# Start-up order of the input layer norm: the vector-row loads move from the sync queue to the scalar queue, the bias-row load comes later, and norm, scale and split steps are interleaved differently on ScalarE and VectorE

A Trainium2 kernel in raw Bass, reviewed for correctness before it was run.

## The reference

~~~python
import jax, jax.numpy as jnp
from jax import lax
import numpy as np
D_MODEL = 1024
BATCH = 1
SEQ = 1024
DEPTH = 1
POOL_WINDOWS = (2, 4, 8, 16)
POOL_GROUPS = len(POOL_WINDOWS)
POOL_GROUP_DIM = D_MODEL // 8
POOL_WIDTH = POOL_GROUPS * POOL_GROUP_DIM
SGU_CHUNK = 128
SGU_HEADS = 8
SGU_WIDTH = D_MODEL
SGU_HEAD_DIM = SGU_WIDTH // SGU_HEADS
N_BRANCHES = 2
IN_WIDTH = POOL_WIDTH + 2 * SGU_WIDTH + N_BRANCHES * D_MODEL
SPLITS = (POOL_WIDTH,
          POOL_WIDTH + SGU_WIDTH,
          POOL_WIDTH + 2 * SGU_WIDTH,
          POOL_WIDTH + 2 * SGU_WIDTH + D_MODEL)
N_EXPERTS = 16
CAPACITY_FACTOR = 2
D_EXPERT = 2 * D_MODEL
ALPHA = (2 * DEPTH) ** 0.25
BETA = (8 * DEPTH) ** -0.25
LN_EPS = 1e-5
kernel_name = "hybrid_pool_sgu_ec_moe_deepnorm"
def layer_norm(x, g, b):
    xf = x.astype(jnp.float32)
    mu = jnp.mean(xf, axis=-1, keepdims=True)
    xc = xf - mu
    var = jnp.mean(xc * xc, axis=-1, keepdims=True)
    return (xc * lax.rsqrt(var + LN_EPS) * g + b).astype(x.dtype)
def multiscale_pool(a):
    S = a.shape[1]
    af = a.astype(jnp.float32)
    cs = jnp.concatenate([jnp.zeros_like(af[:, :1]), jnp.cumsum(af, axis=1)], axis=1)
    t = jnp.arange(S)
    outs = []
    for g, w in enumerate(POOL_WINDOWS):
        lo = jnp.clip(t - w // 2, 0, S)
        hi = jnp.clip(t + w // 2, 0, S)
        sl = slice(g * POOL_GROUP_DIM, (g + 1) * POOL_GROUP_DIM)
        csg = cs[:, :, sl]
        count = (hi - lo).astype(jnp.float32)[None, :, None]
        outs.append((csg[:, hi] - csg[:, lo]) / count - af[:, :, sl])
    return jnp.concatenate(outs, axis=-1).astype(a.dtype)
def spatial_gating(u, v, ln_g, ln_b, w_s, b_s):
    B, S, _ = v.shape
    v = layer_norm(v, ln_g, ln_b)
    vc = v.reshape(B, S // SGU_CHUNK, SGU_CHUNK, SGU_HEADS, SGU_HEAD_DIM)
    mixed = jnp.einsum('hpq,bcqhd->bcphd', w_s, vc) + b_s.T[None, None, :, :, None]
    return u * mixed.reshape(B, S, SGU_WIDTH)
def hybrid_mixer(h, w_in, b_in, pool_w, pool_scale, sgu_ln_g, sgu_ln_b, sgu_w, sgu_b, p_a, p_b, w_out):
    B, S, _ = h.shape
    proj = h @ w_in + b_in
    a, u, v, ga, gb = jnp.split(proj, SPLITS, axis=-1)
    pa = multiscale_pool(a).reshape(B, S, POOL_GROUPS, POOL_GROUP_DIM)
    ya = jnp.einsum('bsgc,gcd->bsgd', pa, pool_w).reshape(B, S, POOL_WIDTH) * pool_scale
    yb = spatial_gating(jax.nn.gelu(u), jax.nn.gelu(v), sgu_ln_g, sgu_ln_b, sgu_w, sgu_b)
    merged = jax.nn.sigmoid(ga) * (ya @ p_a) + jax.nn.sigmoid(gb) * (yb @ p_b)
    return merged @ w_out
def expert_choice_ffn(h, w_router, w_gate, w_up, w_down):
    B, S, D = h.shape
    cap = CAPACITY_FACTOR * S // N_EXPERTS
    affinity = jax.nn.softmax((h @ w_router).astype(jnp.float32), axis=-1)
    gates, idx = lax.top_k(jnp.swapaxes(affinity, 1, 2), cap)
    xe = jax.vmap(lambda hb, ib: hb[ib])(h, idx)
    hid = jax.nn.silu(jnp.einsum('becd,edf->becf', xe, w_gate)) * jnp.einsum('becd,edf->becf', xe, w_up)
    ye = jnp.einsum('becf,efd->becd', hid, w_down) * gates[..., None].astype(h.dtype)
    return jax.vmap(
        lambda yb, ib: jnp.zeros((S, D), yb.dtype).at[ib.reshape(-1)].add(yb.reshape(-1, D))
    )(ye, idx)
def setup_inputs(seed: int = 0) -> dict:
    key = jax.random.key(seed)
    ks = jax.random.split(key, 24)
    def nrm(k, shape, scale):
        return jax.random.normal(k, shape, jnp.float32) * scale
    L, D = DEPTH, D_MODEL
    return {
        "x": nrm(ks[0], (BATCH, SEQ, D), 1.0),
        "in_ln_g": 1.0 + nrm(ks[1], (D,), 0.01),
        "in_ln_b": nrm(ks[2], (D,), 0.01),
        "w_in": nrm(ks[3], (L, D, IN_WIDTH), D ** -0.5),
        "b_in": nrm(ks[4], (L, IN_WIDTH), 0.01),
        "pool_w": nrm(ks[5], (L, POOL_GROUPS, POOL_GROUP_DIM, POOL_GROUP_DIM), POOL_GROUP_DIM ** -0.5),
        "pool_scale": 1.0 + nrm(ks[6], (L, POOL_WIDTH), 0.1),
        "sgu_ln_g": 1.0 + nrm(ks[7], (L, SGU_WIDTH), 0.01),
        "sgu_ln_b": nrm(ks[8], (L, SGU_WIDTH), 0.01),
        "sgu_w": nrm(ks[9], (L, SGU_HEADS, SGU_CHUNK, SGU_CHUNK), 0.5 * SGU_CHUNK ** -0.5),
        "sgu_b": 1.0 + nrm(ks[10], (L, SGU_HEADS, SGU_CHUNK), 0.1),
        "p_a": nrm(ks[11], (L, POOL_WIDTH, D), BETA * POOL_WIDTH ** -0.5),
        "p_b": nrm(ks[12], (L, SGU_WIDTH, D), BETA * SGU_WIDTH ** -0.5),
        "w_out": nrm(ks[13], (L, D, D), BETA * D ** -0.5),
        "ln1_g": 1.0 + nrm(ks[14], (L, D), 0.01),
        "ln1_b": nrm(ks[15], (L, D), 0.01),
        "w_router": nrm(ks[16], (L, D, N_EXPERTS), D ** -0.5),
        "w_gate": nrm(ks[17], (L, N_EXPERTS, D, D_EXPERT), D ** -0.5),
        "w_up": nrm(ks[18], (L, N_EXPERTS, D, D_EXPERT), D ** -0.5),
        "w_down": nrm(ks[19], (L, N_EXPERTS, D_EXPERT, D), BETA * D_EXPERT ** -0.5),
        "ln2_g": 1.0 + nrm(ks[20], (L, D), 0.01),
        "ln2_b": nrm(ks[21], (L, D), 0.01),
    }
def reference(x, in_ln_g, in_ln_b, w_in, b_in, pool_w, pool_scale, sgu_ln_g, sgu_ln_b, sgu_w, sgu_b,
              p_a, p_b, w_out, ln1_g, ln1_b, w_router, w_gate, w_up, w_down, ln2_g, ln2_b):
    h = layer_norm(x, in_ln_g, in_ln_b)
    for l in range(DEPTH):
        mix = hybrid_mixer(h, w_in[l], b_in[l], pool_w[l], pool_scale[l], sgu_ln_g[l], sgu_ln_b[l],
                           sgu_w[l], sgu_b[l], p_a[l], p_b[l], w_out[l])
        h = layer_norm(ALPHA * h + mix, ln1_g[l], ln1_b[l])
        ffn = expert_choice_ffn(h, w_router[l], w_gate[l], w_up[l], w_down[l])
        h = layer_norm(ALPHA * h + ffn, ln2_g[l], ln2_b[l])
    return h
_drawn_inputs = setup_inputs
def setup_inputs(seed=0):
    import zlib
    import numpy as np
    out = dict(_drawn_inputs(seed))
    spreads = {}
    factors = {'in_ln_g': 4.703,
     'in_ln_b': 5.425,
     'b_in': 8.0,
     'pool_scale': 3.679,
     'sgu_ln_g': 8.0,
     'sgu_ln_b': 8.0,
     'sgu_b': 4.91,
     'ln1_g': 5.102,
     'ln1_b': 5.657,
     'ln2_g': 5.907,
     'ln2_b': 5.493}
    for name, (base, spread) in spreads.items():
        noise = np.random.default_rng([zlib.crc32(name.encode()), seed]).standard_normal(out[name].shape)
        drawn = base * np.exp(spread * noise) if base else spread * noise
        out[name] = __import__('jax').numpy.asarray(drawn.astype(out[name].dtype))
    for name, factor in factors.items():
        out[name] = (out[name] * factor).astype(out[name].dtype)
    return out
~~~

## The kernel before

This version passed the check below.

Parts that the change does not touch are left out, as marked.

~~~python
import concourse.bass as bass
from concourse import mybir
from contextlib import ExitStack
FP = mybir.dt.float32
FR = mybir.dt.float32r
U32 = mybir.dt.uint32
U8 = mybir.dt.uint8
ACT = mybir.ActivationFunctionType
ALU = mybir.AluOpType
AX = mybir.AxisListType
P = 128
D = 1024
S = 1024
KT = D // P
MT = S // P
HALF = 512
WINDOWS = (2, 4, 8, 16)
NG = len(WINDOWS)
PW = NG * P
NE = 16
CAP = 2 * S // NE
F = 2 * D
ALPHA = 2.0 ** 0.25
EPS = 1e-5
PAD = 8
PADW = S + 2 * PAD
BLO = 32
ROW = D + NE
C_A, C_U, C_V, C_GA, C_GB = 0, PW, PW + D, PW + 2 * D, PW + 3 * D
N_BIN = (PW + 4 * D) // P
COL_SCALE, COL_G, COL_B = N_BIN, N_BIN + NG, N_BIN + NG + KT
N_COLS = N_BIN + NG + 2 * KT
U_A, U_GA = 0, 4
U_PA = U_GA + 8
U_V = U_PA + 4
U_U = U_V + 16
U_GP = U_U + 8
U_WO = U_GP + 16
U_END = U_WO + KT
GB_PB = [(kind, n) for n in range(KT - 2) for kind in ("gb", "pb")] + [("gb", 6), ("gb", 7), ("pb", 6), ("pb", 7)]
EU = 24
NRAW = 12
NSPLIT = 3
def hybrid_moe_kernel(nc, x, in_ln_g, in_ln_b, w_in, b_in, pool_w, pool_scale, sgu_ln_g, sgu_ln_b,
# ... lines 45 to 47 left out
    with ctx:
        base = -(-nc.sbuf_base // 32) * 32
        arena = ctx.enter_context(nc.sbuf_tensor("arena", [P, (nc.sbuf_usable_end - base - 32) // 4], FP))
        R_AM = base
        R_HT = R_AM + 32768
        R_VH = R_HT + 65536
        R_VL = R_VH + 32768
        R_WR = R_VL + 32768
        R_WS = R_WR + 8192
        R_T = R_WS + 16384
        R_EX = R_T + 2 * PADW * 4
        R_SM = R_EX + 12288
# ... lines 60 to 70 left out
        def sem(name):
            return ctx.enter_context(nc.semaphore(name))
# ... lines 73 to 86 left out
        R_PA = R_VH + NG * PADW * 4
        g0 = at("g0", [P, D], R_PA)
        b0 = at("b0", [P, D], R_PA + 4096)
        vec_rows = at("vec_rows", [N_COLS, P], R_PA + 10240)
        ws_raw = at("ws_raw", [P, KT, P], R_VH)
        sb_row = at("sb_row", [P, KT, P], R_VH + 4096)
# ... lines 93 to 160 left out
        ps = [ctx.enter_context(nc.psum_tensor(f"ps{i}", [P, HALF], FP)) for i in range(8)]
        h0_dram = nc.dram_tensor("h0_rows", (S, D), FP, kind="Internal").ap()
        hx_dram = nc.dram_tensor("h1_rows", (S, ROW), FP, kind="Internal").ap()
        acc_dram = nc.dram_tensor("acc_rows", (S, D), FP, kind="Internal").ap()
        cs_dram = nc.dram_tensor("cs_rows", (NE, S), U8, kind="Internal").ap()
# ... lines 166 to 170 left out
        x_in = [sem(f"x_in{i}") for i in range(MT)]
        vec_in, ws_in, sb_in, g0_in, b0_in, pw_in, bv_in, ln1_in, ln2_in, rt_in = (
            sem(n) for n in ("vec_in", "ws_in", "sb_in", "g0_in", "b0_in", "pw_in", "bv_in", "ln1_in", "ln2_in", "rt_in"))
        h0_in = [sem(f"h0_in{i}") for i in range(MT)]
        fin_in = [sem(f"fin_in{i}") for i in range(MT)]
# ... lines 176 to 237 left out
        JOB = {name: q for q, name in enumerate(order)}
# ... lines 239 to 241 left out
        EJOB = {name: Q0 + c for c, name in enumerate(e_order)}
# ... lines 243 to 293 left out
            if k >= 5:
                wait_full(eng, ("pb", KT - 1, 1))
            elif k >= 3:
                wait_unit_used(eng, U_WO - 5 + k)
            elif k >= 0:
                eng.wait_ge(mg_lo_done, 2 * k + 2)
            elif i >= U_GA + 2:
                wait_unit_used(eng, i - 2)
        def raw_slot(u):
            return (u + 3) % NRAW
        def e_wait_used(eng, u, e):
            if u < 16 and u % 2:
                e_wait_full(eng, ("gu"[u // 2 % 2], u // 4), e)
            elif u == EU - 1:
                e_wait_full(eng, ("d", 1), e)
            else:
                eng.wait_ge(e_used, 15 * e + (u // 2 + 1 if u < 16 else u - 7))
        w_in_v = w_in[0].rearrange("(k p) n -> p k n", p=P)
        pa_v = p_a[0].rearrange("(k p) n -> p k n", p=P)
        pb_v = p_b[0].rearrange("(k p) n -> p k n", p=P)
        def unit_source(i):
            if i < U_GA:
                return w_in_v[:, :, C_A + P * i:C_A + P * i + P]
            if i < U_PA:
                return w_in_v[:, :, C_GA + P * (i - U_GA):C_GA + P * (i - U_GA) + P]
            if i < U_V:
                return pa_v[:, :, 2 * P * (i - U_PA):2 * P * (i - U_PA) + 2 * P]
            if i < U_U:
                return w_in_v[:, (i - U_V) % 8, C_V:C_V + D]
            if i < U_GP:
                return w_in_v[:, :, C_U + P * (i - U_U):C_U + P * (i - U_U) + P]
            if i < U_WO:
                kind, n = GB_PB[i - U_GP]
                v = pb_v if kind == "pb" else w_in_v[:, :, C_GB:C_GB + D]
                return v[:, :, P * n:P * n + P]
            k = i - U_WO
            return w_out[0, P * k:P * k + P, :]
        def as_source(t, i):
            if U_PA <= i < U_V:
                return t.rearrange("p (k n) -> p k n", n=2 * P)
            if U_V <= i < U_U or i >= U_WO:
                return t
            return t.rearrange("p (k n) -> p k n", n=P)
        wg_v = w_gate[0].rearrange("e (k p) f -> p e k f", p=P)
        wu_v = w_up[0].rearrange("e (k p) f -> p e k f", p=P)
        wd_v = w_down[0].rearrange("e (k p) n -> p e k n", p=P)
        def expert_source(u, e):
            if u < 16:
                j, half = divmod(u, 4)
                v = wu_v if half >= 2 else wg_v
                k = 4 * (half % 2)
                return v[:, bass.ds(e, 1), k:k + 4, HALF * j:HALF * j + HALF].rearrange("p a k f -> p (a k) f")
            k = 2 * (u - 16)
            return wd_v[:, bass.ds(e, 1), k:k + 2, :].rearrange("p a k f -> p (a k) f")
        def held(eng):
            eng.sem_inc(waits_held[eng.engine], 1)
        def flat(t):
            return t.rearrange("p a b -> p (a b)")
        block = ctx.enter_context(nc.Block())
        @block.sync
        def _(sp):
            vec = vec_rows
            sp.dma_start(vec[0:N_BIN, :], b_in[0].rearrange("(c p) -> c p", p=P)).then_inc(vec_in, 16)
            sp.dma_start(vec[COL_SCALE:COL_SCALE + NG, :], pool_scale[0].rearrange("(c p) -> c p", p=P)).then_inc(vec_in, 16)
            sp.dma_start(vec[COL_G:COL_G + KT, :], sgu_ln_g[0].rearrange("(c p) -> c p", p=P)).then_inc(vec_in, 16)
            sp.dma_start(vec[COL_B:COL_B + KT, :], sgu_ln_b[0].rearrange("(c p) -> c p", p=P)).then_inc(vec_in, 16)
            sp.dma_start(xr[:, 0, :], x[0, 0:P, :]).then_inc(x_in[0], 16)
            sp.dma_start(g0[:], in_ln_g.partition_broadcast(P)).then_inc(g0_in, 16)
            sp.dma_start(b0[:], in_ln_b.partition_broadcast(P)).then_inc(b0_in, 16)
            def load_unit(i):
                if i >= 2:
                    sp.wait_ge(w_lo_done, i - 1)
                sp.dma_start(as_source(wr[:, i % 2, :], i), unit_source(i)).then_inc(w_in_s[i % 2], 16)
            for m in range(1, MT):
                sp.dma_start(xr[:, m, :], x[0, P * m:P * m + P, :]).then_inc(x_in[m], 16)
                if m == 1:
                    load_unit(0)
                if m == 3:
                    load_unit(1)
            for i in range(2, U_END):
                load_unit(i)
                if i == 5:
                    for m in range(MT):
                        sp.wait_ge(affine_done, m + 1)
                        sp.dma_start(h0_dram[P * m:P * m + P, :], xr[:, m, :]).then_inc(h0_stored, 16)
            sp.wait_ge(mg_lo_done, KT)
            for u in range(NRAW + NSPLIT):
                if 1 <= u <= MT:
                    wait_full(sp, ("wo", max(u - 1, 1), 1))
                if u >= NRAW:
                    sp.wait_ge(e_lo_first, u - NRAW + 1)
                k = 4 if u < 16 else 2
                sp.dma_start(raw[:, raw_slot(u), :].rearrange("p (k f) -> p k f", k=k), expert_source(u, 0)).then_inc(raw_in[u % NRAW], 16)
            def load(u, e, g):
                sp.wait_ge(e_lo_done, g - NRAW + 1)
                held(sp)
                k = 4 if u < 16 else 2
                sp.dma_start(raw[:, raw_slot(u), :].rearrange("p (k f) -> p k f", k=k), expert_source(u, e)).then_inc(raw_in[u % NRAW], 16)
            with sp.Fori(0, NE - 1) as e:
                for u in range(NRAW + NSPLIT, EU):
                    load(u, e, EU * e + u)
                for u in range(NRAW + NSPLIT):
                    load(u, e + 1, EU * e + EU + u)
            for u in range(NRAW + NSPLIT, EU):
                load(u, NE - 1, EU * (NE - 1) + u)
            sp.wait_ge(scattered, 16 * NE)
            for m in range(MT):
                sp.dma_start(fin[:, m, :], acc_dram[P * m:P * m + P, :]).then_inc(fin_in[m], 16)
            for m in range(MT):
                if m < MT - 1:
                    sp.wait_ge(affine_done, MT + m + 1)
                else:
                    sp.wait_ge(affine_dve, MT + 1)
                sp.dma_start(out[0, P * m:P * m + P, :], fin[:, m, :]).then_inc(out_stored, 16)
            sp.wait_ge(out_stored, 16 * MT)
        @block.gpsimd
        def _(pool):
            steps = [0]
            def link(ins):
                steps[0] += 1
                ins.then_inc(pool_step, 1)
                pool.wait_ge(pool_step, steps[0])
            link(nc.gpsimd.memset(ident[:], 0.0))
            nc.gpsimd.affine_select(out=ident[:], in_=ident[:], compare_op=ALU.not_equal, fill=1.0, base=0,
                                    pattern=[[-1, P]], channel_multiplier=1).then_inc(ident_ok, 1)
            nc.gpsimd.memset(mhalf[:], -0.5).then_inc(consts, 1)
            nc.gpsimd.memset(ones[:], 1.0).then_inc(consts, 1)
            nc.gpsimd.iota(slot_no[:], [[0, 1]], base=0, channel_multiplier=1,
                           allow_small_or_imprecise_dtypes=True).then_inc(consts, 1)
            nc.gpsimd.memset(apad[:, :, 0:PAD], 0.0).then_inc(pad_done, 1)
            nc.gpsimd.memset(apad[:, :, PAD + S:PADW], 0.0).then_inc(pad_done, 1)
            def rsqrt(i):
                pool.wait_ge(stats_done, i + 1)
                nc.gpsimd.tensor_tensor(rstd[:, i % 2:i % 2 + 1], veps[:, i % 2:i % 2 + 1], mhalf[:], ALU.pow).then_inc(rstd_done, 1)
            def bias_add(t, b, n):
                pool.wait_ge(rs_done, n + 1)
                nc.gpsimd.tensor_tensor(t, t, b, ALU.add).then_inc(affine_done, 1)
            pool.wait_ge(consts, 3)
            rsqrt(0)
            pool.wait_ge(b0_in, 16)
            for m in range(MT):
                if m + 1 < MT:
                    rsqrt(m + 1)
                bias_add(xr[:, m, :], b0[:], m)
            wait_full(pool, "cols")
            pool.dma_start(pw_raw[:], pool_w[0].rearrange("g c d -> c g d")).then_inc(pw_in, 16)
# ... lines 440 to 448 left out
            pool.dma_start(sb_row[:].rearrange("p h q -> p (h q)"),
                           sgu_b[0].rearrange("h p -> (h p)").partition_broadcast(P)).then_inc(sb_in, 16)
            nc.gpsimd.memset(bv_raw[:], 0.0).then_inc(bvr_ok, 1)
            pool.wait_ge(bvr_ok, 1)
            for r in (0, BLO):
                pool.dma_start(bv_raw[r:r + 1, :], b_in[0:1, C_V:C_V + D]).then_inc(bv_in, 16)
            for m in range(MT):
                rsqrt(MT + m)
            wait_full(pool, ("pb", KT - 1, 1))
            pool.wait_ge(h0_stored, 16 * MT)
            pool.dma_start(g1[:], ln1_g[0].partition_broadcast(P)).then_inc(ln1_in, 16)
            pool.dma_start(b1[:], ln1_b[0].partition_broadcast(P)).then_inc(ln1_in, 16)
            pool.dma_start(w_rt[:], w_router[0].rearrange("(k p) e -> p k e", p=P)).then_inc(rt_in, 16)
            for m in range(MT):
# ... lines 463 to 475 left out
            def load_counts(e):
                pool.dma_start(csb[:], cs_dram[bass.ds(e, 1), :].rearrange("a s -> (a s)").partition_broadcast(P)).then_inc(csb_in, 16)
            def gather(e):
                pool.wait_ge(idx_done, e + 1)
                held(pool)
                nc.gpsimd.indirect_dma_start(out=xe[:], out_offset=None, in_=hx_dram[:, :],
                                             in_offset=bass.IndirectOffsetOnAxis(ap=idx_g[:], axis=0)).then_inc(gathered, 16)
            def keep_gates(e):
                pool.wait_ge(gathered, 16 * e + 16)
                pool.wait_ge(gate_s_done, e)
                held(pool)
                nc.gpsimd.tensor_copy(gate_g[:], xe[:, bass.ds(D + e, 1)]).then_inc(gate_done, 1)
            gather(0)
            pool.wait_ge(cs_stored, 16)
            load_counts(1)
            for i in range(2):
                pool.wait_ge(acc_stored[i], 16 * MT // 2)
            pool.dma_start(g2[:], ln2_g[0].partition_broadcast(P)).then_inc(ln2_in, 16)
            pool.dma_start(b2[:], ln2_b[0].partition_broadcast(P)).then_inc(ln2_in, 16)
            pool.wait_ge(gathered, 16)
            nc.gpsimd.tensor_copy(gate_g[:], xe[:, D:D + 1]).then_inc(gate_done, 1)
            def body(e, left, first=False):
                pool.wait_ge(gate_done, e + 1)
                if not first:
                    pool.wait_ge(idx_s_done, e)
                    held(pool)
                nc.gpsimd.tensor_copy(idx_m[:], idx_g[:]).then_inc(idx_m_done, 1)
                if left > 0:
                    gather(e + 1)
                if left > 1:
                    load_counts(e + 2)
                if not first:
                    pool.wait_ge(scattered, 16 * e)
                    pool.wait_ge(ye_done, 2 * e)
                pool.wait_ge(idx_m_done, e + 1)
                held(pool)
                nc.gpsimd.tensor_copy(gate_s[:], gate_g[:]).then_inc(gate_s_done, 1)
                nc.gpsimd.tensor_copy(idx_s[:], idx_m[:]).then_inc(idx_s_done, 1)
                if left > 0:
                    keep_gates(e + 1)
                pool.wait_ge(ye_done, 2 * e + 2)
                pool.wait_ge(idx_s_done, e + 1)
                held(pool)
                nc.gpsimd.indirect_dma_start(out=acc_dram[:, :], out_offset=bass.IndirectOffsetOnAxis(ap=idx_s[:], axis=0),
                                             in_=ye[:], in_offset=None, compute_op=ALU.add).then_inc(scattered, 16)
            body(0, NE - 1, first=True)
            with pool.Fori(1, NE - 2) as e:
                body(e, 2)
            body(NE - 2, 1)
            body(NE - 1, 0)
            pool.wait_ge(ln2_in, 32)
            rsqrt(3 * MT)
            for m in range(MT):
                if m + 1 < MT:
                    rsqrt(3 * MT + m + 1)
                if m < MT - 1:
                    bias_add(fin[:, m, :], b2[:], MT + m)
        @block.scalar
        def _(act):
            def w_hi(i):
                act.wait_ge(w_in_s[i % 2], 16 * (i // 2 + 1))
                wait_halves_free(act, i)
                nc.scalar.activation(halves(i)[0], wr[:, i % 2, :], ACT.Copy).then_inc(w_hi_done, 1)
            def rstd_part(t, i, n):
                act.wait_ge(norm_done, n + 1)
                act.wait_ge(rstd_done, i + 1)
                nc.scalar.activation(t, t, ACT.Copy, scale=rstd[:, i % 2:i % 2 + 1]).then_inc(rs_done, 1)
            wait_full(act, "cols")
            nc.scalar.activation(cols[:], bank("cols")[:, 0:N_COLS], ACT.Copy).then_inc(cols_done, 1)
            act.wait_ge(cols_done, 1)
            act.sem_inc(free("cols"), 1)
            def h_hi_part(m):
                for i in range(2):
                    wait_full(act, ("h", m, i))
                    nc.scalar.activation(hT_hi[:, 4 * i:4 * i + 4, P * m:P * m + P],
                                         bank(("h", m, i))[:].rearrange("p (k t) -> p k t", t=P), ACT.Copy).then_inc(hT_hi_done, 1)
            def a_evac(g, i):
                wait_full(act, ("a", g, i))
                act.wait_ge(pad_done, 2)
                nc.scalar.activation(apad[:, g, PAD + HALF * i:PAD + HALF * i + HALF], bank(("a", g, i))[:], ACT.Identity,
                                     bias=cols[:, g:g + 1]).then_inc(apad_done, 1)
                act.wait_ge(apad_done, NG * i + g + 1)
                act.sem_inc(free(("a", g, i)), 1)
            x_rstd = lambda m: rstd_part(xr[:, m, :], m, m)
            x_rstd(0)
            w_hi(0)
            x_rstd(1)
            x_rstd(2)
            for m in range(2):
                h_hi_part(m)
                x_rstd(m + 3)
            h_hi_part(2)
            h_hi_part(3)
            w_hi(1)
            x_rstd(5)
            h_hi_part(4)
            w_hi(2)
            x_rstd(6)
            a_evac(0, 0)
            h_hi_part(5)
            w_hi(3)
            x_rstd(7)
            a_evac(1, 0)
            h_hi_part(6)
            w_hi(4)
            a_evac(2, 0)
            h_hi_part(7)
            w_hi(5)
            a_evac(3, 0)
            for g in range(NG):
                a_evac(g, 1)
            def sigmoid_ga(n):
                c = C_GA // P + n
                for i in range(2):
                    wait_full(act, ("ga", n, i))
                    nc.scalar.activation(am[:, n, HALF * i:HALF * i + HALF], bank(("ga", n, i))[:], ACT.Sigmoid,
                                         bias=cols[:, c:c + 1]).then_inc(free(("ga", n, i)), 1)
            def pa_hi_part(g):
                act.wait_ge(pa_f_done, g + 1)
                if g:
                    wait_full(act, ("ya", g - 1, 1))
                nc.scalar.activation(pa_hi[:], tt[0][:, 0:S], ACT.Copy).then_inc(pa_hi_done, 1)
            def ya_hi_part(g):
                for i in range(2):
                    wait_full(act, ("ya", g, i))
                    nc.scalar.activation(ya_hi[:, g, HALF * i:HALF * i + HALF], bank(("ya", g, i))[:], ACT.Copy,
                                         scale=cols[:, COL_SCALE + g:COL_SCALE + g + 1]).then_inc(ya_hi_done, 1)
            act.wait_ge(pw_in, 16)
            nc.scalar.activation(pw_hi[:], pw_raw[:], ACT.Copy).then_inc(pw_hi_done, 1)
            for n in range(KT):
                w_hi(U_GA + n + 2)
                sigmoid_ga(n)
                if 2 <= n < 2 + NG:
                    ya_hi_part(n - 2)
                if 1 <= n < 1 + NG:
                    pa_hi_part(n - 1)
            for i in range(2):
                wait_full(act, ("ws", i))
                nc.scalar.activation(flat(wsT[:, 4 * i:4 * i + 4, :]), bank(("ws", i))[:], ACT.Copy).then_inc(wsT_done, 1)
                nc.scalar.activation(flat(ws_hi[:, 4 * i:4 * i + 4, :]), bank(("ws", i))[:], ACT.Copy).then_inc(ws_hi_done, 1)
            act.wait_ge(consts, 2)
            nc.scalar.activation(ones_r[:], ones[0:BLO + 1, :], ACT.Copy).then_inc(ones_r_done, 1)
            act.wait_ge(bv_in, 32)
            act.wait_ge(pa_lo_done, NG)
            nc.scalar.activation(bv[:], bv_raw[:], ACT.Copy).then_inc(bv_hi_done, 1)
            for i in range(U_PA + 2, U_V + 2):
                w_hi(i)
            def gelu_v(m):
                for j in range(2):
                    wait_full(act, ("v", m, j))
                    nc.scalar.activation(v_f[:, 4 * j:4 * j + 4, m, :], bank(("v", m, j))[:].rearrange("p (h d) -> p h d", d=P),
                                         ACT.Gelu_apprx_tanh).then_inc(v_gelu_done, 1)
                    act.wait_ge(v_gelu_done, 2 * m + j + 1)
                    act.sem_inc(free(("v", m, j)), 1)
            def v_hi_part(m):
                act.wait_ge(norm_done, MT + m + 1)
                if m == 0:
                    act.wait_ge(rr_done, KT)
                    act.wait_ge(bv_done, 1)
                nc.scalar.activation(v_hi[:, :, m, :], v_f[:, :, m, :], ACT.Copy).then_inc(v_hi_done, 1)
            for i in range(U_V + 2, U_V + 9):
                w_hi(i)
            for m in range(3):
                gelu_v(m)
            w_hi(U_V + 9)
            gelu_v(3)
            for m in range(4):
                w_hi(U_V + 10 + m)
                v_hi_part(m)
            for i in range(U_V + 14, U_V + 17):
                w_hi(i)
            for m in range(4, 7):
                gelu_v(m)
            w_hi(U_U + 1)
            gelu_v(7)
            for m in range(4, MT):
# ... lines 652 to 665 left out
            for h in range(KT):
                w_hi(U_U + h + 2)
                if h + 1 < KT:
                    gelu_u(h + 1)
# ... lines 670 to 682 left out
            for i, (kind, n) in enumerate(GB_PB[:-2]):
                if kind == "gb":
                    sigmoid_gb(n)
                w_hi(U_GP + i + 2)
            for k in range(3):
                merged_hi(2 * k)
                merged_hi(2 * k + 1)
                w_hi(U_WO + k)
            merged_hi(6)
            w_hi(U_WO + 3)
            w_hi(U_WO + 4)
            merged_hi(7)
            for k in range(5, KT):
                w_hi(U_WO + k)
            def row_exp(m):
                act.wait_ge(nmax_done, m + 1)
# ... lines 699 to 796 left out
                body(e, False)
            body(NE - 1, True)
            for m in range(MT - 1):
                rstd_part(fin[:, m, :], 3 * MT + m, 2 * MT + m)
        @block.vector
        def _(dve):
            steps = [0]
            def link(ins):
                steps[0] += 1
                ins.then_inc(dve_step, 1)
                dve.wait_ge(dve_step, steps[0])
            def w_lo(i):
                dve.wait_ge(w_hi_done, i + 1)
                hi, lo = halves(i)
                nc.vector.tensor_tensor(lo, wr[:, i % 2, :], hi.bitcast(FP), ALU.subtract).then_inc(w_lo_done, 1)
            def stats(lo_half, hi_half, i):
                s = i % 2
                if i >= 2:
                    dve.wait_ge(rstd_done, i - 1)
                nc.vector.bn_stats(stat[:, s, 0, :], lo_half)
                link(nc.vector.bn_stats(stat[:, s, 1, :], hi_half))
                link(nc.vector.bn_aggr(mean[:, s, :], stat[:, s, :, :]))
                nc.vector.tensor_scalar(veps[:, s:s + 1], mean[:, s, 1:2], EPS, None, ALU.add).then_inc(stats_done, 1)
            def center(t, i):
                s = i % 2
                dve.wait_ge(rstd_done, i + 1)
                return nc.vector.tensor_scalar(t, t, mean[:, s, 0:1], rstd[:, s:s + 1], ALU.subtract, ALU.mult)
            def scale(t, g, i):
                s = i % 2
                return nc.vector.scalar_tensor_tensor(out=t, in0=t, scalar=mean[:, s, 0:1], in1=g, op0=ALU.subtract, op1=ALU.mult)
            def affine(t, b, i):
                s = i % 2
                dve.wait_ge(rstd_done, i + 1)
                return nc.vector.scalar_tensor_tensor(out=t, in0=t, scalar=rstd[:, s:s + 1], in1=b, op0=ALU.mult, op1=ALU.add)
            def hT_lo_part(m):
                for i in range(2):
                    dve.wait_ge(hT_hi_done, 2 * m + i + 1)
                    nc.vector.tensor_tensor(hT_lo[:, 4 * i:4 * i + 4, P * m:P * m + P],
                                            bank(("h", m, i))[:].rearrange("p (k t) -> p k t", t=P),
                                            hT_hi[:, 4 * i:4 * i + 4, P * m:P * m + P].bitcast(FP),
                                            ALU.subtract).then_inc(hT_lo_done, 1)
                    dve.wait_ge(hT_lo_done, 2 * m + i + 1)
                    dve.sem_inc(free(("h", m, i)), 1)
            def x_norm(m):
                dve.wait_ge(x_in[m], 16)
                stats(xr[:, m, 0:HALF], xr[:, m, HALF:D], m)
                if m == 0:
                    dve.wait_ge(g0_in, 16)
                scale(xr[:, m, :], g0[:], m).then_inc(norm_done, 1)
            x_norm(0)
            x_norm(1)
            w_lo(0)
            x_norm(2)
            hT_lo_part(0)
            x_norm(3)
            hT_lo_part(1)
            x_norm(4)
            hT_lo_part(2)
            hT_lo_part(3)
            w_lo(1)
            x_norm(5)
            hT_lo_part(4)
            w_lo(2)
            x_norm(6)
            hT_lo_part(5)
            w_lo(3)
            x_norm(7)
            hT_lo_part(6)
            w_lo(4)
            hT_lo_part(7)
            w_lo(5)
            def pool_group(g):
                w = WINDOWS[g]
                dve.wait_ge(apad_done, NG + g + 1)
                if g:
                    dve.wait_ge(pa_hi_done, g)
                    dve.wait_ge(pa_lo_done, g)
                src, n, width, step = apad[:, g, :], PADW, 1, 0
                side = 0 if (g + 1) % 2 else 1
                while width < w:
                    n -= width
                    dst = tt[side]
                    if 2 * width == w:
                        s0 = PAD - w // 2
                        link(nc.vector.tensor_tensor(dst[:, 0:S], src[:, s0:s0 + S], src[:, s0 + width:s0 + width + S], ALU.add))
                    else:
                        link(nc.vector.tensor_tensor(dst[:, 0:n], src[:, 0:n], src[:, width:width + n], ALU.add))
                    src = dst
                    side ^= 1
                    width *= 2
                assert src is tt[0]
                for a, b, c in ((0, PAD, 0), (S - PAD, S, PAD)):
                    ins = nc.vector.tensor_tensor(tt[0][:, a:b], tt[0][:, a:b], edge[:, g, c:c + PAD], ALU.mult)
                    link(ins)
                nc.vector.scalar_tensor_tensor(out=tt[0][:, 0:S], in0=tt[0][:, 0:S], scalar=1.0 / w,
                                               in1=apad[:, g, PAD:PAD + S], op0=ALU.mult, op1=ALU.subtract).then_inc(pa_f_done, 1)
            def pa_lo_part(g):
                dve.wait_ge(pa_hi_done, g + 1)
                dve.wait_ge(pa_f_done, g + 1)
                nc.vector.tensor_tensor(pa_lo[:], tt[0][:, 0:S], pa_hi[:].bitcast(FP), ALU.subtract).then_inc(pa_lo_done, 1)
            def ya_lo_part(g):
                for i in range(2):
                    dve.wait_ge(ya_hi_done, 2 * g + i + 1)
                    nc.vector.scalar_tensor_tensor(out=ya_lo[:, g, HALF * i:HALF * i + HALF], in0=bank(("ya", g, i))[:],
                                                   scalar=cols[:, COL_SCALE + g:COL_SCALE + g + 1],
                                                   in1=ya_hi[:, g, HALF * i:HALF * i + HALF].bitcast(FP),
                                                   op0=ALU.mult, op1=ALU.subtract).then_inc(ya_lo_done, 1)
                    dve.wait_ge(ya_lo_done, 2 * g + i + 1)
                    dve.sem_inc(free(("ya", g, i)), 1)
            dve.wait_ge(consts, 4 + sum(w - 1 for w in WINDOWS))
            dve.wait_ge(pw_hi_done, 1)
            nc.vector.tensor_tensor(pw_lo[:], pw_raw[:], pw_hi[:].bitcast(FP), ALU.subtract).then_inc(pw_lo_done, 1)
            for n in range(KT):
                w_lo(U_GA + n + 2)
                if 1 <= n < 1 + NG:
                    pa_lo_part(n - 1)
                if n < NG:
                    pool_group(n)
                if 2 <= n < 2 + NG:
                    ya_lo_part(n - 2)
            def pa_merge(n):
                for i in range(2):
                    wait_full(dve, ("pa", n, i))
                    s = slice(HALF * i, HALF * i + HALF)
                    nc.vector.tensor_tensor(am[:, n, s], am[:, n, s], bank(("pa", n, i))[:], ALU.mult).then_inc(am_done, 1)
                    dve.wait_ge(am_done, 2 * n + i + 1)
                    dve.sem_inc(free(("pa", n, i)), 1)
            for i in range(2):
                dve.wait_ge(ws_hi_done, i + 1)
                nc.vector.tensor_tensor(flat(ws_lo[:, 4 * i:4 * i + 4, :]), bank(("ws", i))[:],
                                        flat(ws_hi[:, 4 * i:4 * i + 4, :]).bitcast(FP), ALU.subtract).then_inc(ws_lo_done, 1)
                dve.wait_ge(ws_lo_done, i + 1)
# ... lines 929 to 932 left out
            for i in range(4):
                w_lo(U_PA + i + 2)
                if i == 1:
                    dve.wait_ge(sb_in, 16)
                    dve.wait_ge(cols_done, 1)
                    for h in range(KT):
                        wait_full(dve, ("rw", h // 4))
                        nc.vector.scalar_tensor_tensor(out=rr[:, h, :], in0=bank(("rw", h // 4))[:, P * (h % 4):P * (h % 4) + P],
                                                       scalar=cols[:, COL_B + h:COL_B + h + 1], in1=sb_row[:, h, :],
                                                       op0=ALU.mult, op1=ALU.add).then_inc(rr_done, 1)
                        if h % 4 == 3:
# ... lines 944 to 955 left out
            for i in range(U_V + 2, U_V + 9):
                w_lo(i)
            v_stats(0)
            v_stats(1)
            w_lo(U_V + 9)
            for m in range(4):
                v_center(m)
                if m < 2:
                    v_stats(m + 2)
                w_lo(U_V + 10 + m)
                v_lo_part(m)
            for i in range(U_V + 14, U_V + 17):
                w_lo(i)
            v_stats(4)
            v_stats(5)
            w_lo(U_U + 1)
            for m in range(4, MT):
                v_center(m)
# ... lines 974 to 978 left out
            def gate_head(h):
                for i in range(2):
                    wait_full(dve, ("mix", h, i))
                    s = slice(HALF * i, HALF * i + HALF)
                    link(nc.vector.scalar_tensor_tensor(
                        out=yb_f[:, h, s].rearrange("p (c t) -> p c t", t=P), in0=bank(("mix", h, i))[:].rearrange("p (c t) -> p c t", t=P),
                        scalar=cols[:, COL_G + h:COL_G + h + 1], in1=rr[:, h, :].unsqueeze(1).broadcast_to([P, 4, P]),
                        op0=ALU.mult, op1=ALU.add))
                    dve.sem_inc(free(("mix", h, i)), 1)
# ... lines 988 to 992 left out
            for h in range(KT):
                w_lo(U_U + h + 2)
                gate_head(h)
                if h:
# ... lines 997 to 1010 left out
            for i, (kind, n) in enumerate(GB_PB[:-2]):
                if kind == "pb":
                    pb_merge(n)
                w_lo(U_GP + i + 2)
            for k in range(3):
                merged_lo(2 * k)
                merged_lo(2 * k + 1)
                w_lo(U_WO + k)
            pb_merge(6)
            merged_lo(6)
            w_lo(U_WO + 3)
            pb_merge(7)
            w_lo(U_WO + 4)
            merged_lo(7)
            for k in range(5, KT):
                w_lo(U_WO + k)
            def residual(m):
                for j in range(2):
# ... lines 1029 to 1128 left out
        def _(pe):
# ... lines 1130 to 1133 left out
            pe.wait_ge(ident_ok, 1)
            pe.wait_ge(vec_in, 64)
            nc.tensor.transpose(bank("cols")[:, 0:N_COLS], vec_rows[:], ident[0:N_COLS, 0:N_COLS]).then_inc(full("cols"), 1)
            def h_transpose(m):
                pe.wait_ge(affine_done, m + 1)
# ... lines 1139 to 1350 left out
_INS = ["x", "in_ln_g", "in_ln_b", "w_in", "b_in", "pool_w", "pool_scale", "sgu_ln_g", "sgu_ln_b", "sgu_w", "sgu_b",
        "p_a", "p_b", "w_out", "ln1_g", "ln1_b", "w_router", "w_gate", "w_up", "w_down", "ln2_g", "ln2_b"]
def kernel(**inputs):
# ... lines 1354 to 1359 left out
    for name in _INS:
        a = _np.ascontiguousarray(inputs[name])
        arrays[f"in_{name}_dram"] = a
        args.append(nc.dram_tensor(f"in_{name}_dram", a.shape, _mybir.dt.from_np(a.dtype), kind="ExternalInput").ap())
    args.append(nc.dram_tensor("out_0_dram", (1, S, D), _mybir.dt.float32, kind="ExternalOutput").ap())
# ... lines 1365 to 1368 left out
~~~

## The change

The change shortens the start of the kernel. The four small loads that fill `vec_rows` go out on the scalar queue, so the sync queue can begin with the first row tile of `x` and `g0`; `b0` follows the second row tile. ScalarE and VectorE then take the normalisation steps for later row tiles earlier, so that the transposes feeding the first projection are not kept waiting. The arithmetic and all the semaphore counts stay as they were.

~~~diff
--- before.py
+++ after.py
@@ -351,23 +351,18 @@
             return t.rearrange("p a b -> p (a b)")
         block = ctx.enter_context(nc.Block())
         @block.sync
         def _(sp):
-            vec = vec_rows
-            sp.dma_start(vec[0:N_BIN, :], b_in[0].rearrange("(c p) -> c p", p=P)).then_inc(vec_in, 16)
-            sp.dma_start(vec[COL_SCALE:COL_SCALE + NG, :], pool_scale[0].rearrange("(c p) -> c p", p=P)).then_inc(vec_in, 16)
-            sp.dma_start(vec[COL_G:COL_G + KT, :], sgu_ln_g[0].rearrange("(c p) -> c p", p=P)).then_inc(vec_in, 16)
-            sp.dma_start(vec[COL_B:COL_B + KT, :], sgu_ln_b[0].rearrange("(c p) -> c p", p=P)).then_inc(vec_in, 16)
             sp.dma_start(xr[:, 0, :], x[0, 0:P, :]).then_inc(x_in[0], 16)
             sp.dma_start(g0[:], in_ln_g.partition_broadcast(P)).then_inc(g0_in, 16)
-            sp.dma_start(b0[:], in_ln_b.partition_broadcast(P)).then_inc(b0_in, 16)
             def load_unit(i):
                 if i >= 2:
                     sp.wait_ge(w_lo_done, i - 1)
                 sp.dma_start(as_source(wr[:, i % 2, :], i), unit_source(i)).then_inc(w_in_s[i % 2], 16)
             for m in range(1, MT):
                 sp.dma_start(xr[:, m, :], x[0, P * m:P * m + P, :]).then_inc(x_in[m], 16)
                 if m == 1:
+                    sp.dma_start(b0[:], in_ln_b.partition_broadcast(P)).then_inc(b0_in, 16)
                     load_unit(0)
                 if m == 3:
                     load_unit(1)
             for i in range(2, U_END):
@@ -539,8 +534,12 @@
             def rstd_part(t, i, n):
                 act.wait_ge(norm_done, n + 1)
                 act.wait_ge(rstd_done, i + 1)
                 nc.scalar.activation(t, t, ACT.Copy, scale=rstd[:, i % 2:i % 2 + 1]).then_inc(rs_done, 1)
+            act.dma_start(vec_rows[0:N_BIN, :], b_in[0].rearrange("(c p) -> c p", p=P)).then_inc(vec_in, 16)
+            act.dma_start(vec_rows[COL_SCALE:COL_SCALE + NG, :], pool_scale[0].rearrange("(c p) -> c p", p=P)).then_inc(vec_in, 16)
+            act.dma_start(vec_rows[COL_G:COL_G + KT, :], sgu_ln_g[0].rearrange("(c p) -> c p", p=P)).then_inc(vec_in, 16)
+            act.dma_start(vec_rows[COL_B:COL_B + KT, :], sgu_ln_b[0].rearrange("(c p) -> c p", p=P)).then_inc(vec_in, 16)
             wait_full(act, "cols")
             nc.scalar.activation(cols[:], bank("cols")[:, 0:N_COLS], ACT.Copy).then_inc(cols_done, 1)
             act.wait_ge(cols_done, 1)
             act.sem_inc(free("cols"), 1)
@@ -559,29 +558,22 @@
             x_rstd = lambda m: rstd_part(xr[:, m, :], m, m)
             x_rstd(0)
             w_hi(0)
             x_rstd(1)
-            x_rstd(2)
-            for m in range(2):
+            for m in range(3):
                 h_hi_part(m)
-                x_rstd(m + 3)
-            h_hi_part(2)
+                x_rstd(m + 2)
             h_hi_part(3)
             w_hi(1)
             x_rstd(5)
+            x_rstd(6)
             h_hi_part(4)
             w_hi(2)
-            x_rstd(6)
-            a_evac(0, 0)
-            h_hi_part(5)
-            w_hi(3)
             x_rstd(7)
-            a_evac(1, 0)
-            h_hi_part(6)
-            w_hi(4)
-            a_evac(2, 0)
-            h_hi_part(7)
-            w_hi(5)
+            for g in range(3):
+                a_evac(g, 0)
+                h_hi_part(5 + g)
+                w_hi(3 + g)
             a_evac(3, 0)
             for g in range(NG):
                 a_evac(g, 1)
             def sigmoid_ga(n):
@@ -854,18 +846,15 @@
             hT_lo_part(2)
             hT_lo_part(3)
             w_lo(1)
             x_norm(5)
+            x_norm(6)
             hT_lo_part(4)
             w_lo(2)
-            x_norm(6)
-            hT_lo_part(5)
-            w_lo(3)
             x_norm(7)
-            hT_lo_part(6)
-            w_lo(4)
-            hT_lo_part(7)
-            w_lo(5)
+            for m in range(5, MT):
+                hT_lo_part(m)
+                w_lo(m - 2)
             def pool_group(g):
                 w = WINDOWS[g]
                 dve.wait_ge(apad_done, NG + g + 1)
                 if g:
~~~

## The check

The check is the build for the chip, then a run in the instruction-level simulator with its race detector on. The run must end, and the outputs must be finite and agree with the reference within bounds. The ways it can end:

A. it passes
B. a data race: two accesses to the same memory (SBUF, PSUM or DRAM) that nothing orders, a PSUM bank conflict among them
C. a semaphore race: a wait that different increments can meet, or an increment or clear that is not ordered with a wait and can change what the wait sees
D. deadlock or hang: instructions wait on each other for ever, whether the build finds the cycle, the simulator stops, or the run times out
E. NaN or inf turns up in an output or on the way
F. wrong values: finite, but they differ from the reference by more than the check allows
G. a read of memory that was never written or still holds another tile's data, or an access out of bounds
H. the build refuses the kernel: no space, an operand or instruction that the hardware rules do not allow, or a check of the builder such as low-precision accumulation
I. the chip stops the program with an error

## The review, before the run

The arithmetic is untouched, so the risks are a wait cycle from the new order, a lost ordering on small shared buffers, and the move of the loads.

**Moved loads.** `vec_rows` has 36 + 4 + 8 + 8 = 56 rows, and the four DMAs fill 0:36, 36:40, 40:48 and 48:56. Each adds 16 to `vec_in`, and TensorE waits with `pe.wait_ge(vec_in, 64)`, the full sum. ScalarE issues all four before `wait_full(act, "cols")`, so it cannot block its own producer. They are plain copies with no cast, which the scalar queue may issue. Reuse of that region follows the `cols` transpose, as before. The removed alias `vec` was local to the sync block. `b0` has its own semaphore and its only reader waits `pool.wait_ge(b0_in, 16)`. No sync wait precedes the load.

**Steps kept.** ScalarE still runs `x_rstd` 0 to 7 in order: 0, 1, then 2, 3, 4 in the loop, then 5, 6, 7. `h_hi_part` covers 0 to 7 and `w_hi` 0 to 5. VectorE still runs `x_norm` 0 to 7, `hT_lo_part` 0 to 7 and `w_lo` 0 to 5; `w_lo(m - 2)` gives 3, 4, 5. Each counter keeps its internal order, so each threshold still names the same event.

**Deadlock, the place deserving least trust.** GpSimd runs `rsqrt(m + 1)` before `bias_add(m)`, so tile m's transpose needs `x_norm(m + 1)` and `x_rstd(m)`.
- `h_hi_part(0)` before `x_rstd(2)`: needs `x_norm(1)` and `x_rstd(0)`, both earlier.
- `h_hi_part(1)`: needs `x_norm(2)`, which follows `w_lo(0)`; `w_hi(0)` is earlier.
- `x_rstd(3)`: `x_norm(3)` follows `hT_lo_part(0)`, satisfied by `h_hi_part(0)`.
- `h_hi_part(2)`: needs `x_norm(3)` and `x_rstd(2)`, both available.
- `x_rstd(4)`: `x_norm(4)` follows `hT_lo_part(1)`, satisfied. Then `h_hi_part(3)` needs `x_norm(4)` and `x_rstd(3)`.
- `x_rstd(6)` before `h_hi_part(4)`: VectorE runs `x_norm(6)` before `hT_lo_part(4)`. Its `rstd_done >= 5` means `rsqrt(4)`, which follows `bias_add(2)`. `rsqrt(6)` needs `bias_add(4)`, hence `x_rstd(4)`.
- `x_rstd(7)`: `x_norm(7)` follows `hT_lo_part(4)` and `w_lo(2)`. ScalarE has already issued `h_hi_part(4)` and `w_hi(2)`. `rsqrt(7)` follows `bias_add(5)`, hence `x_rstd(5)`.

Unit loads 0 and 1 have no wait; unit 2 needs `w_lo_done >= 1`, already reached. No cycle appears.

**Two-slot statistics.**
- `veps[s]`: `stats(i)` waits `rstd_done >= i - 1`, so GpSimd has read the previous value.
- `rstd[s]`: `rsqrt(i)` follows `bias_add(i - 2)`, which waits `rs_done >= i - 1`, so ScalarE has read it.
- `mean[s]`: adjacent `x_norm(5)` and `x_norm(6)` use different slots. Same-slot reuse is in VectorE order, with the linked steps of the other slot between, as with tiles 0, 1 and 2.

**Row tiles.** `xr` passes from VectorE to ScalarE to GpSimd through `norm_done`, `rs_done` and `affine_done`; TensorE and the `h0_dram` store wait on `affine_done`.

**PSUM.** Every bank still goes through full and free. `hT_lo_part` reads after `hT_hi_done`, and `free("cols")` follows `cols_done`. TensorE's order is unchanged, and the moved norm steps depend on none of the evacuations they now precede.

**Numerics and reads.** Operands and formulas are identical, and no tile loses its writer. The remaining doubt is the omitted bank order and buffer map.

Chances: A 93%, B 2%, C 1%, D 2.5%, E 0.2%, F 0.5%, G 0.4%, H 0.3%, I 0.1%.

Forecast: A

## The result

The version passed the check.

## Which parts matter

Each of these was run through the same check:

- the change without its part at lines 355 to 362 (from `vec = vec_rows`) of the kernel before: failed with a data race ("RaceCondition: Single-core race (core 0) / WRITE(vec_rows_65) without proper synchronization with prior op WRITE(vec_rows_65) that updates vec_in to 16, but this WRITE only waited on vec_in >= 0. Both are SDMA packets (numbered per (queue, engine) ring, over the whole run, in the order their producers registered them): prior is packets on HWDGE queue of SP (qSPDynamicHW) engines 0,1,2,3,4,5,6,7,8,9,10,11 (#0 on engine 0); current is packets on HWDGE queue of Activation (qActDynamicHW) engines 0,1,2,3,4,5,6,7,8,9,10,11 (#0 on engine 0): different DMA queu")
- the change without its part at lines 370 to 370 (from `load_unit(0)`) of the kernel before: deadlocked ("DeadlockException: Deadlock detected! / simulate(): machine quiescent with 44 timeline(s) still parked — deadlock: /   core 0 I-167: parked on SemWait { wait: SyncWait { sync_type: semaphore, id: 160, ant_name: Some("w_lo_done"), wait_mode: sem_ge_imm, wait_value: Some(2), wait_reg: None }, receive_overhead_ns: 0 }")
- the change without its part at lines 543 to 543 (from `wait_full(act, "cols")`) of the kernel before: deadlocked ("DeadlockException: Deadlock detected! / simulate(): machine quiescent with 54 timeline(s) still parked — deadlock: /   core 0 I-166: parked on SemWait { wait: SyncWait { sync_type: semaphore, id: 160, ant_name: Some("w_lo_done"), wait_mode: sem_ge_imm, wait_value: Some(1), wait_reg: None }, receive_overhead_ns: 0 }")

## Why

**The vector rows have one writer and one full count.** The four loads now stand on ScalarE just before its `wait_full(act, "cols")`. They fill rows 0:36, 36:40, 40:48 and 48:56, and each adds 16 to `vec_in`. TensorE waits with `pe.wait_ge(vec_in, 64)`, the sum of all four, so no partial count can release the transpose.

The removal and the addition need each other, and two runs show it.
- With the sync loads kept as well, the check reported a data race between `WRITE(vec_rows_65)` on the SP queue and the same write on the Activation queue. The write "only waited on vec_in >= 0". The count of 16 and the engines 0 to 11 fit the 36-row load, since 12 is the largest divisor of 36 up to 16.
- With the ScalarE loads left out, `vec_in` never rises. In code order, ScalarE's `wait_full(act, "cols")` stands before `w_hi(0)`. VectorE's `w_lo(0)` waits on `w_hi_done`. Sync's `load_unit(2)` waits for `w_lo_done` at 1. The tool reported that last wait parked.

Placing the four loads after `wait_full(act, "cols")` should close the same chain. That was not run.

**The `b0` load must come before anything that depends on it.** It now follows the load of tile 1, and no sync wait stands in front of it. After its constants GpSimd runs `rsqrt(0)`, then `pool.wait_ge(b0_in, 16)`, and the rest of its code stands behind that wait.

With the new load left out, `rstd_done` stops at 1. ScalarE passes `x_rstd(0)` and `w_hi(0)` and stops at `x_rstd(1)`. VectorE passes `w_lo(0)` and `x_norm(2)`, then stops at `hT_lo_part(0)`. `w_lo_done` therefore stays at 1, and `load_unit(3)` waits for 2, which is the parked wait in the report. By the same count, a `b0` load issued behind `load_unit(3)` would wait for itself (not run).

**The two reorderings fit each other.** ScalarE now has `x_rstd(6)` before `h_hi_part(4)`, and VectorE has `x_norm(6)` before `hT_lo_part(4)`.
- `x_rstd(6)` needs `norm_done` at 7. VectorE reaches `x_norm(6)` after `hT_lo_part(3)` and `w_lo(1)`, whose partners `h_hi_part(3)` and `w_hi(1)` ScalarE has already issued.
- `x_rstd(6)` also needs `rsqrt(6)`. On GpSimd that follows `bias_add(4)`, which needs `x_rstd(4)`, earlier on ScalarE.

Moving only ScalarE would have deadlocked by the code. In the old VectorE order `hT_lo_part(4)` stands before `x_norm(6)` and waits for `h_hi_part(4)`. That step would stand on ScalarE behind `x_rstd(6)`, which waits for `x_norm(6)`. Moving only VectorE closes no such loop in the lines shown. Neither half was run alone.

**The two-slot statistics keep their guards.** `dve.wait_ge(rstd_done, i - 1)` protects `veps`. `rsqrt(i)` follows `bias_add(i - 2)`, whose `pool.wait_ge(rs_done, n + 1)` shows that ScalarE has read the old `rstd`. These waits go by tile number, and every tile is still taken in order 0 to 7.

**Not settled.** The runs with a part left out cover the load moves only. The pass covers the reordering as a whole, without isolating any guard. Most of TensorE's order and of the buffer map is not printed, and no timing was given.

## On a chip

A pass fixes neither the real arrival times of the loads nor any gain in speed. The Trainium skill's page "DMA: Bandwidth & Descriptors" says that the sync and scalar queues run on the same 16 DMA engines and that a full completion count means the data has landed. The waits shown on these loads should therefore hold on a chip, and by that page the second queue saves only issue time; no chip run is shown.

## The review in hindsight

The forecast was right. What decided it was the walk through both engines in code order, above all the entry for `x_rstd(6)`, which set "VectorE runs `x_norm(6)` before `hT_lo_part(4)`" against ScalarE's new order and followed `rsqrt(6)` back to `x_rstd(4)`.

The later runs bear on the loads alone. The review noted that ScalarE issues the four loads before `wait_full(act, "cols")`, that 64 is the full sum, and that no sync wait precedes the `b0` load. Those runs show that the vector-row loads must be present exactly once and that the `b0` load must be present; none of them moved a load behind a wait, so the placement rests on the code.

The review did not spell out that the two reorderings are unequal partners: by the code, the ScalarE half alone would deadlock, while the VectorE half alone shows no cycle. The verdict did not need this, since both halves were present.

## What to carry to other kernels

When a load moves to another queue, check that exactly one copy remains: here a second copy of the vector-row loads was a data race, and leaving out those loads or the `b0` load was a deadlock whose reported wait was on `w_lo_done`, several steps from the missing load's own semaphore. Place the moved load before every wait on the issuing engine that depends on it, and trace that dependence through the other engines. Let the reader wait for the full sum when several DMAs share a semaphore, since the Trainium skill's DMA page warns that a smaller count does not tell which data has landed.
